# A change to a kernel

A Trainium2 kernel in Tile. Each change is traced through the code before it is run; then its result is given, and at the end why.

## The inputs

From the reference program:

~~~python
D_MODEL = 1024
BATCH = 1
SEQ = 1024
DEPTH = 1
N_META = 16
S5_WIDTH = D_MODEL // 2
S5_GROUP = 16
S5_GROUPS = S5_WIDTH // S5_GROUP
S5_STATE = 64
N_HEADS = D_MODEL // 128
HEAD_DIM = 64
V_DIM = 2 * HEAD_DIM
ATTN_WIDTH = N_HEADS * V_DIM
QK_WIDTH = N_HEADS * 2 * HEAD_DIM
REL_BUCKETS = 32
REL_MAX_DIST = 128
Q_BLOCK = 128
D_FF = 4 * D_MODEL
EPS = 1e-6
OFF_U = 0
OFF_Q = OFF_U + S5_WIDTH
OFF_K = OFF_Q + QK_WIDTH
OFF_V = OFF_K + QK_WIDTH
OFF_GS = OFF_V + ATTN_WIDTH
OFF_GA = OFF_GS + D_MODEL
IN_COLS = OFF_GA + D_MODEL
kernel_name = "hybrid_s5_diffattn_gated_encoder"
~~~

The reference program's inputs, by name, type and shape:

~~~text
x: float32 [1, 1024, 1024]
meta_tokens: float32 [16, 1024]
rel_bias_table: float32 [32, 8]
norm_mix: float32 [1, 1024]
w_in: float32 [1, 1024, 5632]
s5_lambda_re: float32 [1, 2, 32, 64]
s5_lambda_im: float32 [1, 2, 32, 64]
s5_log_step: float32 [1, 2, 32]
s5_b_re: float32 [1, 2, 32, 64, 16]
s5_b_im: float32 [1, 2, 32, 64, 16]
s5_c_re: float32 [1, 2, 32, 16, 64]
s5_c_im: float32 [1, 2, 32, 16, 64]
s5_d: float32 [1, 512]
w_glu_a: float32 [1, 512, 1024]
w_glu_b: float32 [1, 512, 1024]
q_norm: float32 [1, 64]
k_norm: float32 [1, 64]
lambda_q1: float32 [1, 64]
lambda_k1: float32 [1, 64]
lambda_q2: float32 [1, 64]
lambda_k2: float32 [1, 64]
attn_subln: float32 [1, 128]
w_attn_out: float32 [1, 1024, 1024]
w_o: float32 [1, 1024, 1024]
norm_ff: float32 [1, 1024]
w_ff1: float32 [1, 1024, 4096]
w_ff2: float32 [1, 4096, 1024]
~~~

## The kernel

This version passes the check below. Parts that the changes do not touch are left out, as marked.

~~~python
import math
from contextlib import ExitStack
import concourse.bass as bass
import concourse.tile as tile
from concourse import mybir
from concourse._compat import with_exitstack
from concourse.masks import make_identity
F32 = mybir.dt.float32
F32R = mybir.dt.float32r
I32 = mybir.dt.int32
AF = mybir.ActivationFunctionType
ALU = mybir.AluOpType
AX = mybir.AxisListType
PSUM = bass.MemoryType.PSUM
DRAM = bass.MemoryType.DRAM
NM = 16
S = 1024
L = NM + S
D = 1024
KD = D // 128
H = 8
EPS = 1e-6
NT = S // 128
SG = 32
NJ = L // 8
OFF_U, OFF_Q, OFF_K, OFF_V, OFF_GS, OFF_GA = 0, 512, 1536, 2560, 3584, 4608
NREL = 2064
LAM_INIT = 0.8 - 0.6 * math.exp(-0.3 * 0)
def _ins(ap, pos, n):
    dims = [list(v) for v in ap.ap]
    dims.insert(pos, [0, n])
    return bass.AP(ap.tensor, ap.offset, dims)
def _rev(ap, dim=-1):
    dims = [list(v) for v in ap.ap]
    st, n = dims[dim]
    dims[dim] = [-st, n]
    return bass.AP(ap.tensor, ap.offset + st * (n - 1), dims)
def _f(ap):
    return ap.bitcast(F32)
@with_exitstack
def tile_hybrid_encoder(ctx, tc, A, out, dbg=None, stop=None):
    nc = tc.nc
    dbg = dbg or {}
    ctx.enter_context(tc.manual_schedule())
    cst = ctx.enter_context(tc.tile_pool(name="cst", bufs=1))
    wp = ctx.enter_context(tc.tile_pool(name="wp", bufs=2))
    dr = ctx.enter_context(tc.tile_pool(name="dr", bufs=1, space=DRAM))
    def dram(name, shape):
        return dr.tile(shape, F32, tag=name, name=name)
    qd = dram("qd", [H, 2, 128, S])
    kd = dram("kd", [H, 2, 128, L])
    vhd = dram("vhd", [L, D])
    vld = dram("vld", [L, D])
    gd = dram("gd", [2, D, S])
    ud = dram("ud", [512, 8, NJ])
    yd = dram("yd", [SG, 128, 128])
    td = dram("td", [H, NREL])
    gyd = dram("gyd", [D, S])
    od = dram("od", [H, 128, S])
    idn = cst.tile([128, 128], F32, tag="idn", name="idn")
    make_identity(nc, idn)
    V = nc.vector
    def mul(o, a, b):
        V.tensor_tensor(out=o, in0=a, in1=b, op=ALU.mult)
    def split(hi, lo, src, eng=None):
        nc.scalar.copy(hi, src)
        (eng or nc.vector).tensor_tensor(out=lo, in0=src, in1=_f(hi), op=ALU.subtract)
    def mm3(o, l, r, start, stop):
        nc.tensor.matmul(o, l[0], r[0], start=start, stop=False)
        nc.tensor.matmul(o, l[1], r[0], start=False, stop=False)
        nc.tensor.matmul(o, l[0], r[1], start=False, stop=stop)
    def rsqrt(pool, m, shape, name, iters=3):
        y = pool.tile(shape, F32, tag=name + "y", name=name + "y")
        a = pool.tile(shape, F32, tag=name + "a", name=name + "a")
        nc.vector.tensor_scalar(out=y.bitcast(I32), in0=m.bitcast(I32), scalar1=-0.5, scalar2=float(0x5F3759DF),
                                op0=ALU.mult, op1=ALU.add)
        for _ in range(iters):
            nc.vector.tensor_tensor(out=a, in0=y, in1=y, op=ALU.mult)
            nc.vector.scalar_tensor_tensor(out=a, in0=a, scalar=-0.5, in1=m, op0=ALU.mult, op1=ALU.mult)
            nc.vector.scalar_tensor_tensor(out=y, in0=a, scalar=1.5, in1=y, op0=ALU.add, op1=ALU.mult)
        return y
    def exact_exp(pool, o, x, shape, name):
        k = pool.tile(shape, F32, tag="ee_k", name=name + "k")
        r = pool.tile(shape, F32, tag="ee_r", name=name + "r")
        p = pool.tile(shape, F32, tag="ee_p", name=name + "p")
        ti = pool.tile(shape, I32, tag="ee_i", name=name + "i")
        v = nc.vector
        v.tensor_scalar(out=r, in0=x, scalar1=-87.0, scalar2=88.0, op0=ALU.max, op1=ALU.min)
        v.tensor_scalar(out=k, in0=r, scalar1=1.0 / math.log(2.0), scalar2=12582912.0, op0=ALU.mult, op1=ALU.add)
        v.tensor_scalar(out=k, in0=k, scalar1=-12582912.0, scalar2=None, op0=ALU.add)
        v.scalar_tensor_tensor(out=r, in0=k, scalar=-0.693359375, in1=r, op0=ALU.mult, op1=ALU.add)
        v.scalar_tensor_tensor(out=r, in0=k, scalar=2.12194440e-4, in1=r, op0=ALU.mult, op1=ALU.add)
# ... lines 93 to 98 left out
    def weave(main, *sides):
        total = sum(w for w, _ in main)
        done = [0] * len(sides)
        t = 0.0
        for w, fn in main:
            fn()
            t += w
            for i, s in enumerate(sides):
                while done[i] < len(s) and done[i] + 1 <= len(s) * t / total + 1e-9:
                    s[done[i]]()
                    done[i] += 1
        for i, s in enumerate(sides):
            for fn in s[done[i]:]:
                fn()
    def steps_of(gen, n):
        return [lambda: next(gen, None) for _ in range(n)]
    wviews = []
    wtile = {}
    def add_w(*views):
        wviews.append(views)
        return len(wviews) - 1
    def w_dma(i, h):
        if i < len(wviews):
            raw = wp.tile([128, 1024], F32, tag="raw", name=f"raw{i}_{h}")
            v = wviews[i][h]
            nc.sync.dma_start(raw.rearrange("p (a b) -> p a b", a=v.shape[1]), v)
            wtile[i, h] = raw
    def w_hi_part(i, h):
        if i < len(wviews):
            if h == 0:
                wtile[i] = (wp.tile([128, 2, 1024], F32R, tag="wh", name=f"wh{i}"),
                            wp.tile([128, 2, 1024], F32R, tag="wl", name=f"wl{i}"))
            nc.scalar.copy(wtile[i][0][:, h], wtile[i, h])
    def w_lo_part(i, h, eng):
        if i < len(wviews):
            hi, lo = wtile[i]
            eng.tensor_tensor(out=lo[:, h], in0=wtile.pop((i, h)), in1=_f(hi[:, h]), op=ALU.subtract)
    def w_split(i, h, eng=None):
        w_hi_part(i, h)
        w_lo_part(i, h, eng or nc.vector)
    def w_next(i, h):
        w_split(i + 1, h)
        w_dma(i + 2, h)
    def unit(i, steps):
        n = len(steps)
        at_ = {max(1, n // 6): 0, max(2, n // 2): 1}
        outl = []
        for j, (w, fn) in enumerate(steps):
            outl.append((w, fn))
            if j + 1 in at_:
                outl.append((0.0, lambda h=at_[j + 1]: w_next(i, h)))
        return outl
    def w8(i, k, c0, n):
        return [z[:, k // 4, 256 * (k % 4) + c0:256 * (k % 4) + c0 + n] for z in wtile[i]]
    def cols(w, c0):
        v = w[:, c0:c0 + 256].rearrange("(h k p) n -> h p k n", h=2, p=128)
        return add_w(v[0], v[1])
    w_in = A["w_in"][0]
    U_V = [cols(w_in, OFF_V + 256 * u) for u in range(2)]
    U_U = [cols(w_in, OFF_U + 256 * u) for u in range(2)]
    U_V += [cols(w_in, OFF_V + 256 * u) for u in range(2, 4)]
    U_G = [cols(w_in, OFF_GS + 256 * u) for u in range(7)]
    U_K, U_Q = [], []
    for u in range(4):
        U_K.append(cols(w_in, OFF_K + 256 * u))
        U_Q.append(cols(w_in, OFF_Q + 256 * u))
    U_G.append(cols(w_in, OFF_GS + 256 * 7))
    U_Y = []
    for u in range(4):
        U_Y.append(add_w(*[A[x_][0][:, 256 * u:256 * u + 256].rearrange("(k p) n -> p k n", p=128)
                           for x_ in ("w_glu_a", "w_glu_b")]))
    U_A = [cols(A["w_attn_out"][0], 256 * u) for u in range(4)]
    U_O = [[cols(A["w_o"][0], 256 * u) for u in range(4)] for _ in range(2)]
    U_1, U_2 = {}, {}
    def add_ff2(f):
        v = A["w_ff2"][0][256 * f:256 * f + 256, :].rearrange("(k p) n -> k p n", p=128)
        U_2[f] = add_w(*[v[k].rearrange("p (a n) -> p a n", a=1) for k in range(2)])
# ... lines 176 to 181 left out
    hp = pa.enter_context(tc.tile_pool(name="hp", bufs=1))
    vg = pa.enter_context(tc.tile_pool(name="vg", bufs=2))
    hnh = hp.tile([128, KD, L], F32R, tag="hnh", name="hnh")
    hnl = hp.tile([128, KD, L], F32R, tag="hnl", name="hnl")
    PP = {}
    def psum(**bufs):
        if "c" in PP:
            PP["c"].close()
        PP["c"] = ExitStack()
        PP["p"] = PP["c"].enter_context(tc.tile_pool(name="ppa", bufs=1, space=PSUM))
        PP["n"] = bufs
    def pst(shape, tag, name):
        return PP["p"].tile(shape, F32, tag=tag, name=name, bufs=PP["n"][tag])
    def acc_tile(shape, name):
        return pst(shape, "acc", name)
    psum(acc=3, tp=2, sm=1)
    def tok_group(i, c0):
        ps = acc_tile([128, 256], "ps")
        for k in range(KD):
            mm3(ps, (hnh[:, k, c0:c0 + 128], hnl[:, k, c0:c0 + 128]), w8(i, k, 0, 256), k == 0, k == KD - 1)
        return ps
    def chan_group(i, c, t0, n):
        ps = acc_tile([128, n], "ps")
        for k in range(KD):
            mm3(ps, w8(i, k, 128 * c, 128), (hnh[:, k, t0:t0 + n], hnl[:, k, t0:t0 + n]), k == 0, k == KD - 1)
        return ps
    def v_steps(u):
        def step(t):
            c0 = NM + 128 * t if t < NT else 0
            P = 128 if t < NT else NM
            ps = tok_group(U_V[u], c0)
            vh = vg.tile([128, 256], F32R, tag="vh", name="vh")
            vl = vg.tile([128, 256], F32R, tag="vl", name="vl")
            split(vh[:P], vl[:P], ps[:P])
            nc.scalar.dma_start(vhd[c0:c0 + P, 256 * u:256 * u + 256], _f(vh[:P]))
            nc.scalar.dma_start(vld[c0:c0 + P, 256 * u:256 * u + 256], _f(vl[:P]))
        return [(2.6, lambda t=t: step(t)) for t in range(NT + 1)]
    def gate_steps(u):
        def step(c, t):
            n0 = 256 * u + 128 * c
            ps = chan_group(U_G[u], c, NM + 512 * t, 512)
            gt = vg.tile([128, 512], F32, tag="gt", name="gt")
            nc.scalar.activation(gt, ps, AF.Tanh, scale=0.5)
            nc.scalar.dma_start(gd[n0 // D, n0 % D:n0 % D + 128, 512 * t:512 * t + 512], gt)
        return [(5.1, lambda c=c, t=t: step(c, t)) for c in range(2) for t in range(2)]
    def u_steps(u):
        ut = {}
        def step(c, t0, n):
            if t0 == 0:
                ut[c] = prm.tile([128, 8, NJ], F32, tag="ut", name="ut", bufs=1)
            ps = chan_group(U_U[u], c, t0, n)
            nc.scalar.copy(ut[c][:, :, t0 // 8:(t0 + n) // 8], ps.rearrange("p (j t) -> p t j", t=8))
            if t0 + n == L:
                nc.scalar.dma_start(ud[256 * u + 128 * c:256 * u + 128 * c + 128], ut[c])
        return [(3.6, lambda c=c, t0=t0, n=n: step(c, t0, n)) for c in range(2)
                for t0, n in ((0, 344), (344, 352), (696, 344))]
    KEEP = ("pgr", "pgi", "phr", "phi", "bt1", "bt2", "ct1", "ct2", "e2", "rho", "dd")
    def pt(name, shape=(128, 64), tag=None):
        return (s5p if name in KEEP else prm).tile(list(shape), F32, tag=tag or name, name=name)
    def s5_params(P):
        nats = {}
        for nm_, src in (("lr", "s5_lambda_re"), ("li", "s5_lambda_im")):
            nats[nm_] = pt(nm_ + "n", (64, 2, 64))
            for h in range(2):
                nc.sync.dma_start(nats[nm_][:, h], A[src][0].rearrange("r g p -> (r g) p"))
        ls = pt("ls")
        nc.sync.dma_start(ls, A["s5_log_step"].rearrange("o r g -> o (r g)").to_broadcast([128, 64]))
        yield
        l1, l2 = pt("l1", (128, 64, 16)), pt("l2", (128, 64, 16))
        for h in range(2):
            o = slice(64 * h, 64 * h + 64)
            nc.sync.dma_start(l1[o], A["s5_b_im" if h else "s5_b_re"][0].rearrange("r g p c -> p (r g) c"))
            nc.sync.dma_start(l2[o], A["s5_b_re" if h else "s5_b_im"][0].rearrange("r g p c -> p (r g) c"))
# ... lines 255 to 259 left out
        yield
        for nm_ in ("lr", "li"):
            nat = nats[nm_]
            tp = pst([128, 64], "sm", "tp" + nm_)
            nc.tensor.transpose(tp, nat.rearrange("g h p -> g (h p)"), idn[0:64, 0:64])
            P[nm_] = pt(nm_)
            nc.scalar.copy(P[nm_], tp)
        lr, li = P["lr"], P["li"]
        dt, al, th, mag = pt("dt"), pt("al"), pt("th"), pt("mag")
# ... lines 269 to 276 left out
        V.tensor_scalar(out=kk, in0=th, scalar1=1.0 / (2 * math.pi), scalar2=12582912.0, op0=ALU.mult, op1=ALU.add)
        V.tensor_scalar(out=kk, in0=kk, scalar1=-12582912.0, scalar2=None, op0=ALU.add)
        r0 = rr[:, 0]
        V.scalar_tensor_tensor(out=r0, in0=kk, scalar=-6.28125, in1=th, op0=ALU.mult, op1=ALU.add)
        V.scalar_tensor_tensor(out=r0, in0=kk, scalar=-1.9340515136718750e-3, in1=r0, op0=ALU.mult, op1=ALU.add)
        V.scalar_tensor_tensor(out=r0, in0=kk, scalar=-1.2556659146e-6, in1=r0, op0=ALU.mult, op1=ALU.add)
        V.tensor_scalar(out=r0, in0=r0, scalar1=-3.1415925, scalar2=3.1415925, op0=ALU.max, op1=ALU.min)
        V.tensor_scalar(out=rr[:, 1], in0=r0, scalar1=0.5, scalar2=None, op0=ALU.mult)
        sn = pt("sn", (128, 2, 64))
        nc.scalar.activation(sn, rr, AF.Sin)
# ... lines 287 to 308 left out
        for nm_, src in (("r", pr), ("i", pi)):
# ... lines 310 to 339 left out
        G = nc.gpsimd
# ... lines 341 to 365 left out
            def even(ap):
                return ap[o].rearrange("p (r g e) -> p r g e", r=2, e=2)[:, :, :, gp]
# ... lines 368 to 398 left out
    GB = 4
    def s5_tile(tag, shape, b, bufs=1):
        return s5.tile(shape, F32, tag=tag, name=f"{tag}{b}", bufs=bufs)
    def s5_mats(P, b, which):
        g0 = GB * b
        G = nc.gpsimd
        tm = s5_tile("tm", [128, GB, 8, 16], b)
        o = P[which, b] = s5_tile(which, [128, 2, GB, 128], b)
        xr, xi, m1, m2 = [P[z] for z in (("gr", "gi", "b1", "b2") if which == "Gm" else ("hr", "hi", "c1", "c2"))]
        for d in range(2):
            c = slice(32 * d + g0, 32 * d + g0 + GB)
            o4 = o[:, d].rearrange("p g (t c) -> p g t c", t=8)
            G.tensor_tensor(out=o4, in0=_ins(xr[:, c, :], 3, 16), in1=_ins(m1[:, c, :], 2, 8), op=ALU.mult)
            G.tensor_tensor(out=tm, in0=_ins(xi[:, c, :], 3, 16), in1=_ins(m2[:, c, :], 2, 8), op=ALU.mult)
            G.tensor_tensor(out=o4, in0=o4, in1=tm, op=ALU.add)
    def s5_load(P, b):
        U = P["U", b] = s5_tile("U", [128, GB, NJ], b, 2)
        for t in range(8):
            nc.sync.dma_start(U[16 * t:16 * t + 16],
                              ud[64 * b:64 * b + 64, t, :].rearrange("(g c) j -> c g j", c=16))
    def s5_table(P, b):
        TC, TS = s5_tile("TC", [128, 2, 2, NJ], b), s5_tile("TS", [128, 2, 2, NJ], b)
# ... lines 421 to 439 left out
    def s5_batch(P, b):
        g0 = GB * b
        def tl(tag, shape, bufs=1):
            return s5_tile(tag, shape, b, bufs)
# ... lines 444 to 457 left out
        GT = tl("GT", [128, 2, GB, 128])
        for d in range(2):
            ps = pst([128, GB, 128], "sm", "pg")
            for g in range(GB):
                nc.tensor.transpose(ps[:, g], Gm[:, d, g], idn)
            nc.scalar.copy(GT[:, d], ps)
        V.tensor_tensor(out=kt[:, :, 112:128], in0=kt[:, :, 112:128], in1=P["dd"][:, g0:g0 + GB], op=ALU.add)
        if b + 1 < 8:
            s5_mats(P, b + 1, "Gm")
        yield
        M = tl("M", [128, GB, 128])
# ... lines 469 to 471 left out
        for gp in range(2):
            for d in range(2):
                ps = pst([128, 2, NJ], "sm", "px")
                for pr_ in range(2):
                    nc.tensor.matmul(ps[:, pr_], GT[:, d, 2 * pr_ + gp], U[:, 2 * pr_ + gp], start=True, stop=True)
                o = slice(64 * gp, 64 * gp + 64)
                nc.scalar.copy(Xr[o, d], ps[0:64])
                nc.scalar.copy(Xi[o, d], ps[64:128])
        yield
        TC, TS = P["T", b]
# ... lines 482 to 491 left out
        V.tensor_tensor(out=fl(Xi), in0=fl(Xi), in1=fl(Xr), op=ALU.subtract)
        for src, dst in ((t5, Rr), (Xi, Ri)):
            for pr_ in range(2):
                for d in range(2):
                    rho = P["rho"][:, d, 2 * b + pr_:2 * b + pr_ + 1].to_broadcast([128, NJ])
                    i_, o_ = src[:, d, pr_, :], dst[:, d, pr_, 0:NJ]
                    if d:
                        i_, o_ = _rev(i_), _rev(o_)
                    V.tensor_tensor_scan(out=o_, data0=rho, data1=i_, initial=0.0, op0=ALU.mult, op1=ALU.add)
        yield
        MT = tl("MT", [128, GB, 128])
        ps = pst([128, GB, 128], "sm", "pm")
        for g in range(GB):
            nc.tensor.transpose(ps[:, g], M[:, g], idn)
        nc.scalar.copy(MT, ps)
        Sx = tl("Sx", [128, 2, GB, 128])
        for o, x1, t1_, x2, t2_, op in ((0, Rr, TC, Ri, TS, ALU.subtract), (64, Ri, TC, Rr, TS, ALU.add)):
            for d in range(2):
# ... lines 510 to 513 left out
                for gp in range(2):
                    oo = slice(64 * gp, 64 * gp + 64)
                    dst = Sx[o:o + 64, d].rearrange("p (r e) j -> p r e j", e=2)[:, :, gp, 0:n]
                    V.tensor_tensor(out=dst, in0=t5[oo, d, :, 0:n], in1=q4[oo, d, :, 0:n], op=op)
        V.memset(Sx[:, 1, :, 127:128], 0.0)
        yield
        if b + 1 < 8:
            s5_table(P, b + 1)
        yield
        py = pst([128, GB, 128], "sm", "py")
        for g in range(GB):
            nc.tensor.matmul(py[:, g], MT[:, g], U[:, g, 2:NJ], start=True, stop=False)
            nc.tensor.matmul(py[:, g], Hm[:, 0, g], Sx[:, 0, g], start=False, stop=False)
            nc.tensor.matmul(py[:, g], Hm[:, 1, g], Sx[:, 1, g], start=False, stop=True)
        yt = tl("yt", [128, GB, 128], 2)
        y2 = tl("y2", [128, GB, 128])
        nc.scalar.activation(y2, py, AF.Square)
        V.tensor_scalar(out=y2, in0=y2, scalar1=0.044715, scalar2=1.0, op0=ALU.mult, op1=ALU.add)
        mul(y2, y2, py)
        yield
        nc.scalar.activation(y2, y2, AF.Tanh, scale=math.sqrt(2.0 / math.pi))
        y2f, ytf, pyf = (z.rearrange("p g j -> p (g j)") for z in (y2, yt, py))
        V.scalar_tensor_tensor(out=ytf, in0=y2f, scalar=1.0, in1=pyf, op0=ALU.add, op1=ALU.mult)
        nc.sync.dma_start(yd[g0:g0 + GB].rearrange("g p j -> p g j"), yt)
        yield
    nlam = cst.tile([128, 1], F32, tag="nlam", name="nlam")
    sub = cst.tile([128, 1], F32, tag="sub", name="sub")
    def bias_and_lambda(bp):
        nc.sync.dma_start(sub, A["attn_subln"].rearrange("o p -> p o"))
        oh = bp.tile([32, NREL], F32, tag="oh", name="oh")
        tb = bp.tile([32, H], F32, tag="tb", name="tb")
        ts = bp.tile([H, NREL], F32, tag="ts", name="ts")
        nc.sync.dma_start(oh, A["onehot"])
        nc.sync.dma_start(tb, A["rel_bias_table"])
        lq = bp.tile([128, 2, 2, 64], F32, tag="lq", name="lq")
        for z, names in enumerate((("lambda_q1", "lambda_q2"), ("lambda_k1", "lambda_k2"))):
            for a, nm_ in enumerate(names):
                nc.sync.dma_start(lq[:, z, a], A[nm_].to_broadcast([128, 64]))
        yield
        V.tensor_scalar(out=sub, in0=sub, scalar1=1.0 - LAM_INIT, scalar2=None, op0=ALU.mult)
        for c in range(0, NREL, 512):
            n = min(512, NREL - c)
# ... lines 556 to 560 left out
        le = bp.tile([128, 2], F32, tag="le", name="le")
        mul(lq[:, 0], lq[:, 0], lq[:, 1])
        V.tensor_reduce(out=le, in_=lq[:, 0], axis=AX.X, op=ALU.add)
        ex = bp.tile([128, 2], F32, tag="ex", name="ex")
# ... lines 565 to 568 left out
    s5p = ps5.enter_context(tc.tile_pool(name="s5p", bufs=1))
    pxp = ExitStack()
    xp = pxp.enter_context(tc.tile_pool(name="xp", bufs=1))
    nmb = xp.tile([128, D], F32, tag="nmb", name="nmb")
    ms = xp.tile([128, NT + 1], F32, tag="ms", name="ms")
# ... lines 574 to 576 left out
    def x_dma(i):
        xs.append(xp.tile([128, D], F32, tag="xt", name="xt", bufs=NT + 1))
        nc.sync.dma_start(xs[i][:128 if i < NT else NM],
                          A["x"][0, 128 * i:128 * i + 128, :] if i < NT else A["meta_tokens"])
    def x_sq(i):
        P = 128 if i < NT else NM
        jk = xp.tile([128, D], F32, tag="jk", name="jk")
        nc.scalar.activation(jk[:P], xs[i][:P], AF.Square, accum_out=ms[:P, i:i + 1])
    def x_rs(a, b):
        V.tensor_scalar(out=ms[:, a:b], in0=ms[:, a:b], scalar1=1.0 / D, scalar2=EPS, op0=ALU.mult, op1=ALU.add)
        r_ = rsqrt(xp, ms[:, a:b], [128, b - a], f"xr{a}")
        for i in range(a, b):
            rx[i] = r_[:, i - a:i - a + 1]
    def x_norm(i):
        if i <= NT:
            P = 128 if i < NT else NM
            V.scalar_tensor_tensor(out=xs[i][:P], in0=xs[i][:P], scalar=rx[i][:P], in1=nmb[:P], op0=ALU.mult, op1=ALU.mult)
    def x_T(i):
        if i <= NT:
            P = 128 if i < NT else NM
            c0 = NM + 128 * i if i < NT else 0
            tp = pst([128, KD, 128], "tp", "tpx")
            for k in range(KD):
                nc.tensor.transpose(tp[:, k, :P], xs[i][:P, 128 * k:128 * k + 128], idn[:P, :P])
            split(hnh[:, :, c0:c0 + P], hnl[:, :, c0:c0 + P], tp[:, :, :P])
    gen_b = bias_and_lambda(xp)
    x_dma(0)
    nc.scalar.dma_start(nmb, A["norm_mix"].to_broadcast([128, D]))
    next(gen_b)
    w_dma(0, 0)
    w_dma(0, 1)
# ... lines 608 to 651 left out
    prm = pprm.enter_context(tc.tile_pool(name="prm", bufs=1))
# ... lines 653 to 665 left out
    s5 = ps5.enter_context(tc.tile_pool(name="s5", bufs=1))
# ... lines 667 to 670 left out
    for b in range(8):
        side.append(lambda b=b: P5.__setitem__(("gen", b), s5_batch(P5, b)))
        side += [lambda b=b: next(P5["gen", b], None) for _ in range(8)]
    main = unit(U_V[2], v_steps(2)) + unit(U_V[3], v_steps(3))
    for u in range(7):
# ... lines 676 to 680 left out
    kq = pkq.enter_context(tc.tile_pool(name="kq", bufs=2, side="right"))
    pqk = pa.enter_context(ExitStack())
    qk = pqk.enter_context(tc.tile_pool(name="qk", bufs=2))
    qk_w = qk.tile([128, 1], F32, tag="qw", name="qw", bufs=1)
    raws = {}
    kw = qk.tile([128, 1], F32, tag="kw", name="kw")
# ... lines 687 to 690 left out
    def qk_sums(u, is_k, t0, t1):
        raw, ms = raws[u, is_k]
        sq = qk.tile([128, 5, 256], F32, tag="sq", name="sq", bufs=1)[:, 0:t1 - t0]
        nc.scalar.activation(sq, raw[:, t0:t1, :], AF.Square)
        V.tensor_reduce(out=ms[:, 4 * t0:4 * t1], in_=sq.rearrange("p t (m d) -> p (t m) d", d=64), axis=AX.X, op=ALU.add)
    def qk_steps(u, is_k):
        nt = NT + 1 if is_k else NT
        def step(t):
            if t == 0:
                raws[u, is_k] = (qk.tile([128, NT + 1, 256], F32, tag="qraw", name="qraw"),
                                 qk.tile([128, 4 * (NT + 1)], F32, tag="ms", name="ms"))
            ps = tok_group((U_K if is_k else U_Q)[u], NM + 128 * t if t < NT else 0)
            nc.scalar.copy(raws[u, is_k][0][:, t, :], ps)
            if t == 3:
                qk_sums(u, is_k, 0, 4)
        return [(2.6, lambda t=t: step(t)) for t in range(nt)]
    def qk_post(u, is_k):
        nt = NT + 1 if is_k else NT
        qk_sums(u, is_k, 4, nt)
        raw, ms = raws.pop((u, is_k))
        ms = ms[:, 0:4 * nt]
        V.tensor_scalar(out=ms, in0=ms, scalar1=1.0 / 64, scalar2=EPS, op0=ALU.mult, op1=ALU.add)
# ... lines 713 to 718 left out
        for a in range(2):
# ... lines 720 to 724 left out
            if is_k:
                tm = pst([128, NM], "sm", "tm")
                nc.tensor.transpose(tm, raw[0:NM, NT, 128 * a:128 * a + 128], idn[0:NM, 0:NM])
            for b in range(2):
                hi, lo = [qk.tile([128, 512 + NM], F32, tag=z, name=z) for z in ("sth", "stl")]
                parts = [(tf[:, 512 * b:512 * b + 512], 0, 512)]
                if is_k and b == 0:
                    parts.append((tm, 512, NM))
                for src, c, w in parts:
                    oh, ol = hi[:, c:c + w], lo[:, c:c + w]
                    if is_k:
                        nc.scalar.activation(_rev(oh).bitcast(F32R), src, AF.Copy, scale=kw)
                        V.scalar_tensor_tensor(out=_rev(ol).bitcast(F32R), in0=src, scalar=kw, in1=_rev(oh),
                                               op0=ALU.mult, op1=ALU.subtract)
                    else:
                        nc.scalar.copy(oh.bitcast(F32R), src)
                        V.tensor_tensor(out=ol.bitcast(F32R), in0=src, in1=oh, op=ALU.subtract)
                dst = kd if is_k else qd
                c0 = 512 * (1 - b) if is_k else 512 * b
                n = 512 + (NM if len(parts) > 1 else 0)
                for z, t_ in enumerate((hi, lo)):
                    for m in range(2):
                        nc.scalar.dma_start(dst[2 * u + a, m, 64 * z:64 * z + 64, c0:c0 + n], t_[64 * m:64 * m + 64, 0:n])
        yield
    side = []
    for u in range(4):
        for is_k in (True, False):
            weave(unit((U_K if is_k else U_Q)[u], qk_steps(u, is_k)), side)
            side = steps_of(qk_post(u, is_k), 6)
    HT = {}
    def load_q(h, p):
        if h >= H:
            return
        c = slice(512 * p, 512 * p + 512)
        for m in range(2):
            qa, qb = [kq.tile([128, 512], F32R, tag=f"Q{z}{m}", name=f"Q{z}{m}", bufs=3) for z in range(2)]
            nc.sync.dma_start(_f(qa), qd[h, m, :, c])
            nc.sync.dma_start(_f(qb[0:64]), qd[h, m, 64:128, c])
            nc.sync.dma_start(_f(qb[64:128]), qd[h, m, 0:64, c])
            HT.setdefault(h, {})["Q", p, m] = qa, qb
    def load_head(h):
        if h >= H:
            return
        K = [kq.tile([128, L], F32R, tag=f"K{m}", name=f"K{m}_{h}") for m in range(2)]
        Tb = kq.tile([128, 896 + L], F32, tag="Tb", name=f"Tb{h}")
        load_q(h, 0)
        for m in range(2):
            nc.sync.dma_start(_f(K[m]), kd[h, m])
        tr = td[h, 0:1]
        nc.sync.dma_start(Tb, bass.AP(tr.tensor, tr.offset, [[1, 128], [1, 896 + L]]))
        HT[h].update(K=K, Tb=Tb, ss=kq.tile([128, NT], F32, tag="ss", name="ss", bufs=3),
                     rz=kq.tile([128, NT, 2], F32, tag="rz", name="rz", bufs=3))
    load_head(0)
    load_q(0, 1)
    weave(unit(U_G[7], gate_steps(7)), side)
    for nm_, t_ in (("qd", qd), ("kd", kd), ("vhd", vhd), ("vld", vld), ("gd", gd), ("ud", ud), ("yd", yd)):
        if nm_ in dbg:
            nc.sync.dma_start(dbg[nm_], t_)
    PP["c"].close()
    pa.close()
    if stop == "A":
        return
    pB = ctx.enter_context(ExitStack())
    yp = pB.enter_context(tc.tile_pool(name="yp", bufs=1))
    at = pB.enter_context(tc.tile_pool(name="at", bufs=2))
    ppb = pB.enter_context(tc.tile_pool(name="ppb", bufs=2, space=PSUM))
    wst = [yp.tile([128, 9 * 128], F32, tag=f"w{i}", name=f"w{i}") for i in range(2)]
    for w_ in wst:
        nc.gpsimd.memset(w_[:, 16:112], 0.0)
    vm = [[yp.tile([128, 128], F32R, tag=f"vm{i}{j}", name=f"vm{i}{j}") for j in range(2)] for i in range(2)]
    for i in range(2):
        for j in range(2):
            nc.gpsimd.memset(_f(vm[i][j]), 0.0)
    def atl(tag, shape, dt=F32, bufs=2):
        return at.tile(shape, dt, tag=tag, name=tag, bufs=bufs)
    def load_v(h):
        if h >= H:
            return
        VV = atl("VV", [128, NT, 2, 128], F32R)
        hc = slice(128 * h, 128 * h + 128)
        nc.sync.dma_start(_f(VV[:, :, 0]), vhd[NM:, hc].rearrange("(t p) e -> p t e", p=128))
        nc.sync.dma_start(_f(VV[:, :, 1]), vld[NM:, hc].rearrange("(t p) e -> p t e", p=128))
        vm1, vm2 = vm[h % 2]
        nc.sync.dma_start(_f(vm1[112:128]), vhd[0:NM, hc])
        nc.sync.dma_start(_f(vm1[0:NM]), vld[0:NM, hc])
        nc.sync.dma_start(_f(vm2[112:128]), vhd[0:NM, hc])
        HT[h].update(VV=VV)
    IT = {}
    CH = ((0, 352), (352, 344), (696, 344))
    def sc_mm(i, m, c):
        h, qt = divmod(i, NT)
        hd = HT[h]
        if i not in IT:
            st = atl("st", [128, 6], bufs=5)
            IT[i] = dict(mn=st[:, 0:2], Z=st[:, 2:4], cf=st[:, 4:6])
        c0, n = CH[c]
        ps = IT[i]["S", m, c] = ppb.tile([128, 352], F32, tag="S", name="S", bufs=4)
        qs = slice(128 * (qt % 4), 128 * (qt % 4) + 128)
        k = hd["K"][m][:, c0:c0 + n]
        qa, qb = hd["Q", qt // 4, m]
        nc.tensor.matmul(ps[:, 0:n], qa[:, qs], k, start=True, stop=False)
        nc.tensor.matmul(ps[:, 0:n], qb[:, qs], k, start=False, stop=True)
    def sc_tt(i, m, c):
        h, qt = divmod(i, NT)
        t = IT[i]
        if "E" not in t:
            t["E"] = atl("E", [128, 2, L])
        c0, n = CH[c]
        mn = t["mn"][:, m:m + 1]
        b0 = 128 * qt + c0
        V.tensor_tensor_reduce(out=t["E"][:, m, c0:c0 + n], in0=t.pop(("S", m, c))[:, 0:n],
                               in1=HT[h]["Tb"][:, b0:b0 + n], scale=1.0,
                               scalar=mn if c else 3.0e38, op0=ALU.add, op1=ALU.min, accum_out=mn)
    def ex_map(i, m):
        t = IT[i]
        nc.scalar.activation(t["E"][:, m], t["E"][:, m], AF.Exp, bias=t["mn"][:, m:m + 1], scale=-1.0,
                             accum_out=t["Z"][:, m:m + 1])
    def w_coef(i):
        t = IT[i]
        rz = HT[i // NT]["rz"][:, i % NT]
        V.reciprocal(rz, t["Z"])
        V.scalar_tensor_tensor(out=t["cf"][:, 0:1], in0=rz[:, 1:2], scalar=nlam, in1=t["Z"][:, 0:1],
                               op0=ALU.mult, op1=ALU.mult)
    def w_comb(i):
        t = IT[i]
        E, w = t.pop("E"), wst[i % 2]
        nc.gpsimd.tensor_scalar(out=E[:, 1], in0=E[:, 1], scalar1=t["cf"][:, 0:1], scalar2=0.0,
                                op0=ALU.mult, op1=ALU.add)
        nc.gpsimd.tensor_tensor(out=w[:, 112:], in0=_rev(E[:, 0]), in1=_rev(E[:, 1]), op=ALU.add)
        nc.gpsimd.tensor_copy(w[:, 0:NM], w[:, 112:128])
    def w_T(i, g):
        w = wst[i % 2]
        tp = ppb.tile([128, 3, 128], F32, tag="wt", name="wt")
        for j in range(3):
            nc.tensor.transpose(tp[:, j], w[:, 128 * (3 * g + j):128 * (3 * g + j) + 128], idn)
        IT[i]["tp", g] = tp
    def w_hi(i, g):
        th, tl_ = IT[i]["b", g] = [atl(z, [128, 3, 128], F32R, 5) for z in ("wth", "wtl")]
        nc.scalar.copy(th, IT[i]["tp", g])
    def w_lo(i, g):
        th, tl_ = IT[i]["b", g]
        V.tensor_tensor(out=tl_, in0=IT[i].pop(("tp", g)), in1=_f(th), op=ALU.subtract)
    def pv(i, g):
        h = i // NT
        t, hd = IT[i], HT[h]
        vm1, vm2 = vm[h % 2]
        if g == 0:
            t["o"] = ppb.tile([128, 2, 128], F32, tag="o", name="o", bufs=1)
        o = t["o"]
        oo = o.rearrange("p a b -> p (a b)")
        for b in (1, 2, 0) if g == 0 else range(3 * g, 3 * g + 3):
            th, tl_ = (z[:, b % 3] for z in t["b", g])
            if b == 0:
                nc.tensor.matmul(o[:, 0], th, vm1, start=False, stop=False)
                nc.tensor.matmul(o[:, 0], tl_, vm2, start=False, stop=False)
            else:
                vv = hd["VV"][:, b - 1]
                nc.tensor.matmul(oo, th, vv.rearrange("p a b -> p (a b)"), start=b == 1, stop=False)
                nc.tensor.matmul(o[:, 0], tl_, vv[:, 0], start=False, stop=b == 8)
    def o_copy(i):
        h, qt = divmod(i, NT)
        t, hd = IT[i], HT[h]
        if qt == 0:
            hd["osb"] = atl("osb", [128, NT, 128])
        nc.scalar.copy(hd["osb"][:, qt], t["o"][:, 0])
    def o_add(i):
        ob = HT[i // NT]["osb"][:, i % NT]
        V.tensor_tensor(out=ob, in0=ob, in1=IT.pop(i)["o"][:, 1], op=ALU.add)
    def o_sq(i):
        h, qt = divmod(i, NT)
        hd = HT[h]
        jk = atl("jk", [128, 128], bufs=1)
        nc.scalar.activation(jk, hd["osb"][:, qt], AF.Square, scale=hd["rz"][:, qt, 0:1], accum_out=hd["ss"][:, qt:qt + 1])
    def o_norm(h):
        hd = HT[h]
        ss, rz = hd["ss"], hd["rz"]
        y, a = atl("ory", [128, NT]), atl("ora", [128, NT])
        V.tensor_scalar(out=ss, in0=ss, scalar1=1.0 / 128, scalar2=EPS, op0=ALU.mult, op1=ALU.add)
        yield
# ... lines 904 to 916 left out
    def o_scale(h, c):
        osb, y = HT[h]["osb"], HT[h]["y"]
        for qt in (2 * c, 2 * c + 1):
            nc.scalar.mul(osb[:, qt], osb[:, qt], y[:, qt:qt + 1])
    def o_T(h, c):
        osb = HT[h]["osb"]
        tp = HT[h]["ot"] = ppb.tile([128, 256], F32, tag="wt", name="ot")
        for j in range(2):
            nc.tensor.transpose(tp[:, 128 * j:128 * j + 128], osb[:, 2 * c + j], idn)
    def o_st(h, c):
        ot = atl("ot", [128, 256])
        nc.scalar.activation(ot, HT[h].pop("ot"), AF.Copy, scale=sub)
        nc.scalar.dma_start(od[h, :, 256 * c:256 * c + 256], ot)
        if c == 3:
            HT.pop(h)
    yTh = yp.tile([128, 4, S], F32R, tag="yTh", name="yTh")
    yTl = yp.tile([128, 4, S], F32R, tag="yTl", name="yTl")
    def y_load(ct):
        yr = atl("osb", [128, 8, 128])
        for g in range(8):
            nc.sync.dma_start(yr[16 * g:16 * g + 16], yd[8 * ct + g].rearrange("(t c) j -> c t j", c=16))
        yield
        src = yr.rearrange("p t j -> p j t")
        hi = yTh[:, ct].rearrange("p (j t) -> p j t", t=8)
        lo = yTl[:, ct].rearrange("p (j t) -> p j t", t=8)
        nc.scalar.mul(hi, src, 0.5)
        V.scalar_tensor_tensor(out=lo, in0=src, scalar=0.5, in1=_f(hi), op0=ALU.mult, op1=ALU.subtract)
        yield
    GL = {}
    def glu_mm(u, c, t, z):
        n0 = 256 * u + 128 * c
        if z == 0:
            gt = atl("ggt", [128, 256])
            nc.sync.dma_start(gt, gd[0, n0:n0 + 128, 256 * t:256 * t + 256])
            GL["dst"] = gyd[n0:n0 + 128, 256 * t:256 * t + 256]
            GL["ps"], GL["gt"] = ppb.tile([128, 2, 256], F32, tag="f", name="f", bufs=1), gt
        ps = GL["ps"]
        GL["z"] = z
        for k in range(4):
            wv = [x_[:, z, 256 * k + 128 * c:256 * k + 128 * c + 128] for x_ in wtile[U_Y[u]]]
            mm3(ps[:, z], wv, (yTh[:, k, 256 * t:256 * t + 256], yTl[:, k, 256 * t:256 * t + 256]), k == 0, k == 3)
    def glu_tanh():
        if GL.get("z") == 1:
            GL["sg"] = atl("sg", [128, 256])
            nc.scalar.activation(GL["sg"], GL["ps"][:, 1], AF.Tanh, scale=0.5)
    def glu_post():
        if GL.get("z") == 1:
            sg = GL["sg"]
            V.scalar_tensor_tensor(out=sg, in0=sg, scalar=1.0, in1=GL["ps"][:, 0], op0=ALU.add, op1=ALU.mult)
            V.scalar_tensor_tensor(out=sg, in0=GL["gt"], scalar=1.0, in1=sg, op0=ALU.add, op1=ALU.mult)
            nc.sync.dma_start(GL["dst"], sg)
            GL["z"] = None
    fill = [(u, c, t, z) for u in range(4) for c in range(2) for t in range(4) for z in range(2)]
    fill.reverse()
    def glu_next():
        if fill:
            glu_mm(*fill.pop())
    def glu_w(part):
        n = 63 - len(fill)
        if n % 16 in (3, 9):
            i, h = U_Y[n // 16] + 1, (n % 16) // 9
            if part:
                w_lo_part(i, h, nc.gpsimd)
                w_dma(i + 1, h)
            else:
                w_hi_part(i, h)
    load_v(0)
    ys = [y_load(ct) for ct in range(4)]
    NI = NT * H
    norm = [iter(())]
    def quarter(f, j, q0):
        h, c = divmod(j - q0, NT)
        if c < 4 and h > 0:
            f(h - 1, c)
    STEPS = ("c11:1 PV0:3 whi:0 oT:1 C12:1 c02:1 hi2:3 c12:1 PV1:3 ot:1 wlo:1 lo2:3 "
             "C10:0 tanh:1 n:2 C00:0 exp0:1 n:0 c10:0 C01:0 C02:0 post:1 c00:0 n:1 n:0 PV2:3 T0:2 "
             "exp1:1 n:1 T1:2 hi0:2 coef:1 n:1 ocopy:3 lo0:2 ns:1 hi1:2 GLU:0 C11:0 oadd:3 lo1:2 c01:0 comb:1 osq:3 T2:2")
    ACTS = {"coef": w_coef, "comb": w_comb, "ocopy": o_copy, "oadd": o_add, "osq": o_sq}
# ... lines 995 to 999 left out
    for g in range(3):
        ACTS[f"T{g}"] = lambda i, g=g: w_T(i, g)
        ACTS[f"hi{g}"] = lambda i, g=g: w_hi(i, g)
        ACTS[f"lo{g}"] = lambda i, g=g: w_lo(i, g)
        ACTS[f"PV{g}"] = lambda i, g=g: pv(i, g)
    FREE = {"GLU": glu_next, "tanh": glu_tanh, "post": glu_post, "whi": lambda: glu_w(0), "wlo": lambda: glu_w(1)}
    QUARTER = {"ns": (o_scale, 5), "oT": (o_T, 6), "ot": (o_st, 6)}
    order = [(n, int(lag)) for n, lag in (z.split(":") for z in STEPS.split())]
    for j in range(NI + max(lag for _, lag in order)):
        h, qt = divmod(j, NT)
        if j < 4:
            next(ys[j])
            next(ys[j])
        for n, lag in order:
            if n in FREE:
                if j >= 4:
                    FREE[n]()
            elif n == "n":
                next(norm[0], None)
            elif n in QUARTER:
                f, q0 = QUARTER[n]
                quarter(f, j, q0)
            elif 0 <= j - lag < NI:
                ACTS[n](j - lag)
        if qt == 1 and h < H:
# ... lines 1025 to 1028 left out
            load_v(h + 1)
        if qt == 2 and h:
            norm[0] = o_norm(h - 1)
    for _ in norm[0]:
        pass
    for c in range(4):
        o_scale(H - 1, c)
        o_T(H - 1, c)
        o_st(H - 1, c)
        if fill:
            glu_next()
            glu_tanh()
            glu_post()
    for nm_, t_ in (("od", od), ("gyd", gyd)):
        if nm_ in dbg:
            nc.sync.dma_start(dbg[nm_], t_)
    pB.close()
    pkq.close()
    if stop == "B":
        return
    big = ctx.enter_context(tc.tile_pool(name="big", bufs=2))
    ppc = ctx.enter_context(tc.tile_pool(name="ppc", bufs=6, space=PSUM))
    def bigt(name, tag):
        return big.tile([128, 8, 512], F32R, tag=tag, name=name)
    pc = ExitStack()
    el = pc.enter_context(tc.tile_pool(name="el", bufs=2))
    op_ = pc.enter_context(tc.tile_pool(name="op", bufs=1))
    oT = [[bigt(f"oT0{z}", "T0") for z in range(2)],
          [op_.tile([128, 8, 512], F32R, tag=f"oT1{z}", name=f"oT1{z}") for z in range(2)]]
    def o_load(t, h):
        ro = el.tile([128, 2, 512], F32, tag="ro", name="ro", bufs=3)
        nc.sync.dma_start(ro, od[h:h + 2, :, 512 * t:512 * t + 512].rearrange("h p n -> p h n"))
        split(oT[t][0][:, h:h + 2], oT[t][1][:, h:h + 2], ro)
    for h in range(0, H, 2):
        o_load(0, h)
    mT = [[bigt(f"mT{t}{z}", f"T{t + 1}") for z in range(2)] for t in range(2)]
    GA = {}
    def c_load(nt, t):
        ga = el.tile([128, 512], F32, tag="ga", name="ga")
        gy = el.tile([128, 512], F32, tag="gy", name="gy")
        nc.sync.dma_start(ga, gd[1, 128 * nt:128 * nt + 128, 512 * t:512 * t + 512])
        nc.sync.dma_start(gy, gyd[128 * nt:128 * nt + 128, 512 * t:512 * t + 512])
        GA[nt, t] = ga, gy
    def c_step(u, c, t):
        nt = 2 * u + c
        c_load(nt, t)
        ps = ppc.tile([128, 512], F32, tag="acc", name="pc")
        for k in range(KD):
            mm3(ps, w8(U_A[u], k, 128 * c, 128), (oT[t][0][:, k], oT[t][1][:, k]), k == 0, k == KD - 1)
        ga, gy = GA.pop((nt, t))
        V.scalar_tensor_tensor(out=ga, in0=ga, scalar=1.0, in1=ps, op0=ALU.add, op1=ALU.mult)
        V.scalar_tensor_tensor(out=gy, in0=ga, scalar=2.0, in1=gy, op0=ALU.mult, op1=ALU.add)
        nc.scalar.mul(mT[t][0][:, nt], gy, 0.25)
        V.scalar_tensor_tensor(out=mT[t][1][:, nt], in0=gy, scalar=0.25, in1=_f(mT[t][0][:, nt]),
                               op0=ALU.mult, op1=ALU.subtract)
    main = []
# ... lines 1085 to 1090 left out
    hq = ctx.enter_context(tc.tile_pool(name="hq", bufs=1))
    hacc = hq.tile([128, NT, D], F32, tag="hacc", name="hacc")
    for i in range(NT):
        nc.sync.dma_start(hacc[:, i], A["x"][0, 128 * i:128 * i + 128])
    n2 = [None, None]
    fp = ctx.enter_context(tc.tile_pool(name="fp", bufs=2))
    pdp = ExitStack()
    dp = pdp.enter_context(tc.tile_pool(name="dp", bufs=1))
    nfb = dp.tile([128, D], F32, tag="nfb", name="nfb")
    nc.sync.dma_start(nfb, A["norm_ff"].to_broadcast([128, D]))
    def d_step(t, u, i):
        ps = ppc.tile([128, 256], F32, tag="acc", name="pd")
        j = slice(128 * (i - 4 * t), 128 * (i - 4 * t) + 128)
        for k in range(KD):
            mm3(ps, (mT[t][0][:, k, j], mT[t][1][:, k, j]), w8(U_O[t][u], k, 0, 256), k == 0, k == KD - 1)
        hs = hacc[:, i, 256 * u:256 * u + 256]
        V.tensor_tensor(out=hs, in0=hs, in1=ps, op=ALU.add)
    def n_norm(t, i):
        jk = dp.tile([128, D], F32, tag="jk", name="jk2", bufs=2)
        ms = dp.tile([128, 1], F32, tag="ms", name="ms2", bufs=2)
# ... lines 1111 to 1115 left out
        tp = ppc.tile([128, KD, 128], F32, tag="tp", name="tp2", bufs=1)
# ... lines 1117 to 1133 left out
    def f1_step(f, c, t):
        if f not in aT:
            a_ = bigt(f"a{f}", "T2")
            aT[f] = [a_[:, 4 * z:4 * z + 4].rearrange("p (c t) n -> p c (t n)", c=2) for z in range(2)]
        ps = ppc.tile([128, 512], F32, tag="acc", name="pe")
        for k in range(KD):
            mm3(ps, w8(U_1[f], k, 128 * c, 128), (n2[t][0][:, k], n2[t][1][:, k]), k == 0, k == KD - 1)
        r = fp.tile([128, 512], F32, tag="r", name="r")
        nc.scalar.activation(r, ps, AF.Relu)
        nc.gpsimd.tensor_tensor(out=r, in0=r, in1=r, op=ALU.mult)
        ts_ = slice(512 * t, 512 * t + 512)
        split(aT[f][0][:, c, ts_], aT[f][1][:, c, ts_], r)
    def f2_step(f, i, n):
        ps = ppc.tile([128, 512], F32, tag="acc", name="pf")
        j = slice(128 * i, 128 * i + 128)
        for k in range(2):
            mm3(ps, (aT[f][0][:, k, j], aT[f][1][:, k, j]), [z[:, k, 512 * n:512 * n + 512] for z in wtile[U_2[f]]],
                k == 0, k == 1)
        hs = hacc[:, i, 512 * n:512 * n + 512]
        V.tensor_tensor(out=hs, in0=hs, in1=ps, op=ALU.add)
        if f == 15 and n == 1:
            nc.sync.dma_start(out[0, 128 * i:128 * i + 128], hacc[:, i])
    def f1(f):
        return unit(U_1[f], [(5.1, lambda c=c, t=t: f1_step(f, c, t)) for t in range(2) for c in range(2)])
    def f2(f):
        return unit(U_2[f], [(1.3, lambda i=i, n=n: f2_step(f, i, n)) for i in range(NT) for n in range(2)])
# ... lines 1160 to 1166 left out
_INS = ["x", "meta_tokens", "rel_bias_table", "norm_mix", "w_in", "s5_lambda_re", "s5_lambda_im", "s5_log_step",
# ... lines 1168 to 1170 left out
_OUTS = [((1, S, D), "float32")]
def _rel_onehot():
    import numpy as np
    starts = [0, 1, 2, 3, 4, 5, 6, 7, 8, 12, 16, 23, 32, 46, 64, 91]
    rel = S - 1 - np.arange(NREL)
    n = np.abs(rel)
    b = np.searchsorted(np.asarray(starts), n, side="right") - 1 + 16 * (rel > 0)
    oh = np.zeros((32, NREL), np.float32)
    oh[b, np.arange(NREL)] = 1.0
    return oh
def kernel(**inputs):
# ... lines 1182 to 1190 left out
    for k, a in arrays.items():
        aps[k[3:-5]] = nc.dram_tensor(k, a.shape, mybir.dt.from_np(a.dtype), kind="ExternalInput").ap()
    shape, dtype = _OUTS[0]
    out = nc.dram_tensor("out_0_dram", shape, mybir.dt.from_np(_np.dtype(dtype)), kind="ExternalOutput").ap()
# ... lines 1195 to 1199 left out
~~~

## The check

Each version is built for the chip and then run in the instruction-level simulator with its race detector on. The run must end, and the outputs must be finite and agree with the reference within bounds. A version can fail by a data race, a semaphore race, a deadlock, NaN or inf, wrong values, a read of memory that it has not written, or a refusal by the build. The simulator fills memory that was never written with NaN and refuses most reads of bytes that still belong to an earlier tile. Tile gives a tile its slot at its first write; tiles of one tag take their slots in the order in which the code first writes them, while other ready work may be reordered; a deadlock over slots is found when the kernel is built.

## Change 1, to the kernel above

~~~diff
--- before.py
+++ after.py
@@ -49,11 +49,10 @@
         return dr.tile(shape, F32, tag=name, name=name)
     qd = dram("qd", [H, 2, 128, S])
     kd = dram("kd", [H, 2, 128, L])
-    vhd = dram("vhd", [L, D])
-    vld = dram("vld", [L, D])
+    vd = dram("vd", [2, L, D])
     gd = dram("gd", [2, D, S])
     ud = dram("ud", [512, 8, NJ])
-    yd = dram("yd", [SG, 128, 128])
+    yd = dram("yd", [4, 128, 8, 128])
     td = dram("td", [H, NREL])
     gyd = dram("gyd", [D, S])
     od = dram("od", [H, 128, S])
@@ -205,16 +204,20 @@
         for k in range(KD):
             mm3(ps, w8(i, k, 128 * c, 128), (hnh[:, k, t0:t0 + n], hnl[:, k, t0:t0 + n]), k == 0, k == KD - 1)
         return ps
+    held = []
+    def later(dst=None, src=None):
+        if held:
+            nc.scalar.dma_start(*held.pop())
+        if dst is not None:
+            held.append((dst, src))
     def v_steps(u):
         def step(t):
             c0 = NM + 128 * t if t < NT else 0
             P = 128 if t < NT else NM
             ps = tok_group(U_V[u], c0)
-            vh = vg.tile([128, 256], F32R, tag="vh", name="vh")
-            vl = vg.tile([128, 256], F32R, tag="vl", name="vl")
-            split(vh[:P], vl[:P], ps[:P])
-            nc.scalar.dma_start(vhd[c0:c0 + P, 256 * u:256 * u + 256], _f(vh[:P]))
-            nc.scalar.dma_start(vld[c0:c0 + P, 256 * u:256 * u + 256], _f(vl[:P]))
+            vv = vg.tile([128, 2, 256], F32R, tag="vv", name="vv", bufs=3)
+            split(vv[:P, 0], vv[:P, 1], ps[:P])
+            later(vd[:, c0:c0 + P, 256 * u:256 * u + 256].rearrange("z p n -> p z n"), _f(vv[:P]))
         return [(2.6, lambda t=t: step(t)) for t in range(NT + 1)]
     def gate_steps(u):
         def step(c, t):
@@ -534,7 +537,9 @@
         nc.scalar.activation(y2, y2, AF.Tanh, scale=math.sqrt(2.0 / math.pi))
         y2f, ytf, pyf = (z.rearrange("p g j -> p (g j)") for z in (y2, yt, py))
         V.scalar_tensor_tensor(out=ytf, in0=y2f, scalar=1.0, in1=pyf, op0=ALU.add, op1=ALU.mult)
-        nc.sync.dma_start(yd[g0:g0 + GB].rearrange("g p j -> p g j"), yt)
+        for g in range(GB):
+            gg = (g0 + g) % 8
+            nc.sync.dma_start(yd[g0 // 8, 16 * gg:16 * gg + 16].rearrange("c t j -> t c j"), yt[:, g])
         yield
     nlam = cst.tile([128, 1], F32, tag="nlam", name="nlam")
     sub = cst.tile([128, 1], F32, tag="sub", name="sub")
@@ -742,9 +747,8 @@
                 dst = kd if is_k else qd
                 c0 = 512 * (1 - b) if is_k else 512 * b
                 n = 512 + (NM if len(parts) > 1 else 0)
-                for z, t_ in enumerate((hi, lo)):
-                    for m in range(2):
-                        nc.scalar.dma_start(dst[2 * u + a, m, 64 * z:64 * z + 64, c0:c0 + n], t_[64 * m:64 * m + 64, 0:n])
+                later(dst[2 * u + a, 1, :, c0:c0 + n], lo[:, 0:n])
+                nc.scalar.dma_start(dst[2 * u + a, 0, :, c0:c0 + n], hi[:, 0:n])
         yield
     side = []
     for u in range(4):
@@ -758,9 +762,10 @@
         c = slice(512 * p, 512 * p + 512)
         for m in range(2):
             qa, qb = [kq.tile([128, 512], F32R, tag=f"Q{z}{m}", name=f"Q{z}{m}", bufs=3) for z in range(2)]
-            nc.sync.dma_start(_f(qa), qd[h, m, :, c])
-            nc.sync.dma_start(_f(qb[0:64]), qd[h, m, 64:128, c])
-            nc.sync.dma_start(_f(qb[64:128]), qd[h, m, 0:64, c])
+            d = slice(64 * m, 64 * m + 64)
+            nc.sync.dma_start(_f(qa), qd[h, :, d, c])
+            nc.sync.dma_start(_f(qb[0:64]), qd[h, 1, d, c])
+            nc.sync.dma_start(_f(qb[64:128]), qd[h, 0, d, c])
             HT.setdefault(h, {})["Q", p, m] = qa, qb
     def load_head(h):
         if h >= H:
@@ -769,7 +774,7 @@
         Tb = kq.tile([128, 896 + L], F32, tag="Tb", name=f"Tb{h}")
         load_q(h, 0)
         for m in range(2):
-            nc.sync.dma_start(_f(K[m]), kd[h, m])
+            nc.sync.dma_start(_f(K[m]), kd[h, :, 64 * m:64 * m + 64, :])
         tr = td[h, 0:1]
         nc.sync.dma_start(Tb, bass.AP(tr.tensor, tr.offset, [[1, 128], [1, 896 + L]]))
         HT[h].update(K=K, Tb=Tb, ss=kq.tile([128, NT], F32, tag="ss", name="ss", bufs=3),
@@ -777,7 +782,8 @@
     load_head(0)
     load_q(0, 1)
     weave(unit(U_G[7], gate_steps(7)), side)
-    for nm_, t_ in (("qd", qd), ("kd", kd), ("vhd", vhd), ("vld", vld), ("gd", gd), ("ud", ud), ("yd", yd)):
+    later()
+    for nm_, t_ in (("qd", qd), ("kd", kd), ("vd", vd), ("gd", gd), ("ud", ud), ("yd", yd)):
         if nm_ in dbg:
             nc.sync.dma_start(dbg[nm_], t_)
     PP["c"].close()
@@ -802,12 +808,12 @@
             return
         VV = atl("VV", [128, NT, 2, 128], F32R)
         hc = slice(128 * h, 128 * h + 128)
-        nc.sync.dma_start(_f(VV[:, :, 0]), vhd[NM:, hc].rearrange("(t p) e -> p t e", p=128))
-        nc.sync.dma_start(_f(VV[:, :, 1]), vld[NM:, hc].rearrange("(t p) e -> p t e", p=128))
+        for z in range(2):
+            nc.sync.dma_start(_f(VV[:, :, z]), vd[z, NM:, hc].rearrange("(t p) e -> p t e", p=128))
         vm1, vm2 = vm[h % 2]
-        nc.sync.dma_start(_f(vm1[112:128]), vhd[0:NM, hc])
-        nc.sync.dma_start(_f(vm1[0:NM]), vld[0:NM, hc])
-        nc.sync.dma_start(_f(vm2[112:128]), vhd[0:NM, hc])
+        nc.sync.dma_start(_f(vm1[112:128]), vd[0, 0:NM, hc])
+        nc.sync.dma_start(_f(vm1[0:NM]), vd[1, 0:NM, hc])
+        nc.sync.dma_start(_f(vm2[112:128]), vd[0, 0:NM, hc])
         HT[h].update(VV=VV)
     IT = {}
     CH = ((0, 352), (352, 344), (696, 344))
@@ -932,9 +938,8 @@
     yTh = yp.tile([128, 4, S], F32R, tag="yTh", name="yTh")
     yTl = yp.tile([128, 4, S], F32R, tag="yTl", name="yTl")
     def y_load(ct):
-        yr = atl("osb", [128, 8, 128])
-        for g in range(8):
-            nc.sync.dma_start(yr[16 * g:16 * g + 16], yd[8 * ct + g].rearrange("(t c) j -> c t j", c=16))
+        yr = atl("yr", [128, 8, 128], bufs=1)
+        nc.sync.dma_start(yr, yd[ct])
         yield
         src = yr.rearrange("p t j -> p j t")
         hi = yTh[:, ct].rearrange("p (j t) -> p j t", t=8)
@@ -1007,12 +1012,13 @@
     order = [(n, int(lag)) for n, lag in (z.split(":") for z in STEPS.split())]
     for j in range(NI + max(lag for _, lag in order)):
         h, qt = divmod(j, NT)
+        if 1 <= j < 5:
+            next(ys[j - 1])
         if j < 4:
-            next(ys[j])
             next(ys[j])
         for n, lag in order:
             if n in FREE:
-                if j >= 4:
+                if j >= 5:
                     FREE[n]()
             elif n == "n":
                 next(norm[0], None)
~~~

### Trace

1. The hunks in order.
 - DRAM: `vd` [2, L, D] replaces `vhd`/`vld`; `yd` becomes [4, 128, 8, 128].
 - `held`/`later`: a one-deep postponement of ACT-queue DMAs.
 - `v_steps`: one tile `vv` [128, 2, 256], tag "vv", bufs=3, one store.
 - `s5_batch`: four stores per batch into the new `yd`.
 - `qk_post`: two stores of 128 partitions instead of four; `lo` goes through `later`.
 - `load_q`, `load_head`: reads of the new [head, z, 64·m+d, col] layout.
 - A flush `later()` after the last phase A weave; dbg names.
 - `load_v`: reads `vd`.
 - `y_load`: tag "yr", bufs=1, one load.
 - Main loop of phase B: the two halves of `y_load` sit one trip apart, and `FREE` starts at `j >= 5` instead of `j >= 4`.

2. `later` in `v_steps`. Trip t writes `vv` in slot t%3, then `later` issues the store of trip t-1 and holds its own. Trip 3 needs slot 0, whose store was issued in trip 1. Does a slot wait on a store not yet issued? No, every reader of slot t is issued two trips before its reuse. At t=8, P=16: `vd[:, 0:16, ...]` rearranged is [16, 2, 256], as is `vv[:16]`. The last held `vv` is issued by the first `later` in `qk_post(0, True)`; `vg` stays open until `pa.close()`.

3. `later` in `qk_post`. `stl` has two slots (the printed `qk` pool has bufs=2). The second `lo` is written, then the first `lo`'s store is issued; the third `lo` reuses slot 0 after that. The final `lo` is flushed by `later()` before `pa.close()`. `load_head(0)` and `load_q(0, 1)` precede that flush, but read head 0 only, written in u=0, whose held stores had gone out by then. Every store precedes its reads in the code, so Tile orders them through the DRAM tile.

4. Layout of q and k. Old: `dst[head, m, 64z + d]` from `t_[64m + d]`. New: `dst[head, z, 64m + d]`. The reader takes `kd[h, :, 64m:64m+64, :]`, giving z-major rows, hi in 0:64 and lo in 64:128 of `K[m]`, as before. `qb[0:64]` takes z=1 and `qb[64:128]` z=0, also as before. The source there has shape [2, 64, n] and the destination [128, n]: equal counts in the same flat order. Whether the builder accepts the unequal ranks is not shown by the printed lines; no finding is built on it.

5. `yd`. `yt[:, g]` has partitions 16t+c; it goes to `yd[g0//8, 16gg + c, t, j]`, with destination order (t, c, j). For b=0: groups 0..3, gg 0..3, block 0; for b=7: g0=28, block 3, gg 4..7. All 4×128 rows are written. `yr` then has partition 16gg+c and free (t, j), identical to the old per-group load. The [8, 16, 128] against [128, 128] shape is the same open matter as in step 4.

6. `yr` with one slot. Trip 0: `next(ys[0])` loads. Trip 1: `next(ys[0])` computes hi and lo, then `next(ys[1])` loads. Trip 4: `next(ys[3])` computes. The slot is read out before its next first write in every trip, and `yTh`/`yTl` are complete before `FREE` at j=5. This closes without a cycle.

7. Space in phase B, in bytes per partition:
 - `cst` 576, `wp` 40960, and `kq` 16640+15488+24576+288 = 56992;
 - `yp` 9216+2048+32768 = 44032;
 - `at` 16384+160+16640+15360+8192+512+128+2048·3 = 63520, plus `yr` 4096 = 67616.
 The sum is 210176, against 208 KiB = 212992 (the Trainium skill's SBUF page says about 208 KiB). It fits by about 2,700, as far as the printed tiles go; part of `o_norm` is left out. In phase A `vg` grows by 2048; that total cannot be formed.

8. `FREE` now starts at j=5. What does one trip less do to the GLU pipeline? `fill` has 4·2·4·2 = 64 entries; the greatest lag in `STEPS` is 3, so j runs 0..66. Old: j=4..66, 63 calls, entries 0..62. New: j=5..66, 62 calls, entries 0..61. Entry n has z = n%2.
 In `STEPS`, `tanh` and `post` stand before `GLU`. First trips: j=5 finds no "z" in `GL`, then issues entry 0. j=6: z=0, so tanh and post do nothing; entry 1 is issued. j=7: z=1, so tanh and post complete the pair (0, 1), then entry 2. A pair's completion therefore comes in the trip after its odd entry. `glu_w` uses n = 63 - len(fill), so weights keep pace: the n=57 event falls at j=63, before the loop ends.

9. The last trips. j=65 issues entry 60 = (3, 1, 2, 0): n0=896, `GL["dst"] = gyd[896:1024, 512:768]`. j=66: tanh and post see z=0; then entry 61 = (3, 1, 2, 1) sets z=1. The loop ends with that pair unfinished.
 The tail runs, for c=0: `glu_next()` first. It pops entry 62 = (3, 1, 3, 0), and with z == 0 replaces `GL["gt"]`, `GL["dst"]`, `GL["ps"]` and sets `GL["z"] = 0`. `glu_tanh` and `glu_post` then test for 1 and do nothing. For c=1, entry 63 sets z=1 and the pair (62, 63) is stored to columns 768:1024.
 Does any other line store pair (60, 61)? The only store is `nc.sync.dma_start(GL["dst"], sg)` in `glu_post`, and its destination has been overwritten. Old code ended the loop on entry 62 (even), so the tail's entry 63 completed it; the shift by one trip breaks the parity.

10. Who reads the gap? `c_load(7, 1)` reads `gyd[896:1024, 512:1024]`, whose first 256 columns nobody has written; `gyd` is a DRAM tile of its own tag with bufs=1. The printed `c_step` covers nt=7, t=1 by its `2 * u + c` with u=3, c=1; the calling loop is left out, but the result needs all of `mT`. The bytes are filled with NaN, and would flow through `gy` into `mT[1]` and `hacc`. The dropped PSUM tile "f" has no reader left, so its slot frees after its matmuls: no deadlock.

11. Weighing. The held stores, new layouts and `yr` slot close; the shape pairing is undecided but serves flat-equal transfers. The lost GLU pair is certain on every schedule. It is first met as a DMA load from never-written DRAM; NaN in the output would be its consequence. The forecast is a read of unwritten memory.

Verdict before the run: it reads memory that it has not written, or goes out of bounds (chance of passing: 4 in 100).

### Result

The version produced NaN or inf.

~~~text
NonfiniteError: gyd_72 has 32768 nan elements, 50%
~~~

## Trying a fix

Steps 9 and 10 found it: pair (60, 61) is never stored. The 32768 nan elements are its 128·256 block of `gyd`, 50% of the 128·512 load in `c_load(7, 1)`. The pending pair must be finished before the tail pops entry 62.

~~~diff
--- before.py
+++ after.py
@@ -1038,4 +1038,6 @@
     for _ in norm[0]:
         pass
+    glu_tanh()
+    glu_post()
     for c in range(4):
         o_scale(H - 1, c)
~~~

At loop end `GL["z"]` is 1, so the two added calls store pair (60, 61) to `gyd[896:1024, 512:768]` and clear z. The tail then issues entries 62 and 63 and stores that pair, making 32 stores. The single slot of "f" is read out before entry 62 writes it, and no tile is added. The remaining risk is a wrong value in the new layouts, whose index arithmetic closes in steps 4 and 5. Chance of passing: 93 in 100.

The patched version passed the check.

The run confirms that finishing the open pair ahead of the tail is enough for the simulator; the patched version was not run on a chip. The try's "no tile is added" holds for tags and space only: the added `glu_tanh()` takes one more tile of tag "sg", in the slots that the tag already has. The patch cures the fault, adds no wait beyond the data's own, and gives up no part of the change. Restoring `if j >= 4:` is another place to mend, by the code, since `next(ys[3])` already precedes the loop over `order` at j=4; that was not run.

## Why change 1 failed

The rule comes from the code: a GLU pair reaches `gyd` only through `glu_post`, which stores to `GL["dst"]` when `GL["z"]` is 1, and `glu_mm` with `z == 0` overwrites that state.

Before the change the loop made an odd number of calls, so it ended on an even entry, with the earlier pair already stored and only its partner left for the tail.

By the code a chip would be harmed too: leftover DRAM bytes would enter `mT` (not run).

The trace in hindsight. The trace was right that the version fails and where, but it named another class: the result is NaN or inf, not a read of unwritten memory. Step 9 decided it, on the count of calls in step 8, and step 10's region is the one that the try matched to the message.

Step 11 missed in the class it chose: the unwritten bytes of `gyd` are filled with NaN, and the run reported them as NaN elements.

Steps 4 and 5 left open whether the builder takes transfers of unequal rank. The patched version keeps those lines and passes, so the build accepts them. It also keeps the held stores, the single `yr` slot and the phase B tiles that steps 2, 3, 6 and 7 judged sound. Step 10 leaned on the left-out calling loop of `c_step`; the message agrees with it. Part of `o_norm` was left out of the print from which step 7's sum was made.

To carry over. When the first or last trip of a software-pipelined filler loop is moved, recount its calls to the last trip and check which half-done item the tail inherits, and whether the tail finishes that item before it starts the next and overwrites the shared state.
